# A change to a kernel

A Trainium2 kernel in Tile. Each change is traced through the code before it is run; then its result is given, and at the end why.

## The reference

~~~python
import math
import jax, jax.numpy as jnp
from jax import lax
import numpy as np
D_MODEL = 2048
BATCH = 1
SEQ = 512
DEPTH = 2
HEAD_DIM = 128
H_FOX = 6
H_DSA = 6
H_MEM = 4
D_FOX = H_FOX * HEAD_DIM
D_DSA = H_DSA * HEAD_DIM
D_MEMG = H_MEM * HEAD_DIM
D_MIX = D_FOX + D_DSA + D_MEMG
IDX_HEADS = 16
IDX_DIM = 64
INDEX_TOPK = 256
N_MEM = 256
Q_BLOCK = 128
ROPE_THETA = 10000.0
LN_EPS = 1e-5
ALPHA = (2 * DEPTH) ** 0.25
BETA = (8 * DEPTH) ** -0.25
NEG = -1e30
SPLITS = (
    D_FOX, D_FOX, D_FOX, D_FOX, H_FOX,
    D_DSA, D_DSA, D_DSA, D_DSA,
    IDX_HEADS * IDX_DIM, IDX_DIM, IDX_HEADS,
    D_MEMG, D_MEMG,
)
N_IN = sum(SPLITS)
kernel_name = "hybrid_fox_dsa_memory_deepnorm"
def rope(x, pos):
    d = x.shape[-1]
    half = d // 2
    inv_freq = ROPE_THETA ** (-jnp.arange(half, dtype=jnp.float32) / half)
    ang = pos.astype(jnp.float32)[:, None] * inv_freq[None, :]
    cos = jnp.cos(ang)[None, :, None, :].astype(x.dtype)
    sin = jnp.sin(ang)[None, :, None, :].astype(x.dtype)
    x1, x2 = x[..., :half], x[..., half:]
    return jnp.concatenate([x1 * cos - x2 * sin, x2 * cos + x1 * sin], axis=-1)
def to_blocks(a):
    b, s = a.shape[0], a.shape[1]
    return jnp.moveaxis(a.reshape(b, s // Q_BLOCK, Q_BLOCK, *a.shape[2:]), 1, 0)
def from_blocks(a):
    a = jnp.moveaxis(a, 0, 1)
    return a.reshape(a.shape[0], a.shape[1] * a.shape[2], *a.shape[3:])
def fox_attention(q, k, v, cum_logf):
    b, s, h, d = q.shape
    scale = d ** -0.5
    key_pos = jnp.arange(s)
    c_keys = jnp.transpose(cum_logf, (0, 2, 1))
    q_pos = key_pos.reshape(s // Q_BLOCK, Q_BLOCK)
    def one_block(args):
        qb, cb, tb = args
        sc = jnp.einsum('bqhd,bkhd->bhqk', qb, k).astype(jnp.float32) * scale
        sc = sc + (jnp.transpose(cb, (0, 2, 1))[:, :, :, None] - c_keys[:, :, None, :])
        causal = tb[:, None] >= key_pos[None, :]
        sc = jnp.where(causal[None, None], sc, NEG)
        p = jax.nn.softmax(sc, axis=-1).astype(v.dtype)
        return jnp.einsum('bhqk,bkhd->bqhd', p, v)
    out = lax.map(one_block, (to_blocks(q), to_blocks(cum_logf), q_pos))
    return from_blocks(out)
def dsa_attention(q, k, v, q_idx, k_idx, w_idx):
    b, s, h, d = q.shape
    topk = min(INDEX_TOPK, s // 4)
    scale = d ** -0.5
    idx_scale = IDX_DIM ** -0.5
    key_pos = jnp.arange(s)
    q_pos = key_pos.reshape(s // Q_BLOCK, Q_BLOCK)
    def one_block(args):
        qb, qib, wb, tb = args
        rel = jax.nn.relu(jnp.einsum('bqhi,bki->bqhk', qib, k_idx).astype(jnp.float32) * idx_scale)
        score = jnp.einsum('bqhk,bqh->bqk', rel, wb.astype(jnp.float32))
        causal = tb[:, None] >= key_pos[None, :]
        score = jnp.where(causal[None], score, NEG)
        _, sel = lax.top_k(score, topk)
        valid = sel <= tb[None, :, None]
        kg = jax.vmap(lambda kk, ii: kk[ii])(k, sel)
        vg = jax.vmap(lambda vv, ii: vv[ii])(v, sel)
        sc = jnp.einsum('bqhd,bqkhd->bhqk', qb, kg).astype(jnp.float32) * scale
        sc = jnp.where(jnp.transpose(valid, (0, 1, 2))[:, None], sc, NEG)
        p = jax.nn.softmax(sc, axis=-1).astype(vg.dtype)
        return jnp.einsum('bhqk,bqkhd->bqhd', p, vg)
    out = lax.map(one_block, (to_blocks(q), to_blocks(q_idx), to_blocks(w_idx), q_pos))
    return from_blocks(out)
def memory_attention(q, k_mem, v_mem):
    scale = q.shape[-1] ** -0.5
    sc = jnp.einsum('bshd,bmhd->bhsm', q, k_mem).astype(jnp.float32) * scale
    p = jax.nn.softmax(sc, axis=-1).astype(v_mem.dtype)
    return jnp.einsum('bhsm,bmhd->bshd', p, v_mem)
def layer_norm(z, g, b):
    zf = z.astype(jnp.float32)
    mu = jnp.mean(zf, axis=-1, keepdims=True)
    var = jnp.mean(jnp.square(zf - mu), axis=-1, keepdims=True)
    out = (zf - mu) * lax.rsqrt(var + LN_EPS) * g.astype(jnp.float32) + b.astype(jnp.float32)
    return out.astype(z.dtype)
def hybrid_layer(x, mem, w_in, b_forget, w_mem_kv, w_out, ln_gain, ln_bias):
    b, s, _ = x.shape
    pos = jnp.arange(s)
    h = jnp.einsum('bsd,dn->bsn', x, w_in)
    offsets = np.cumsum(SPLITS)[:-1].tolist()
    (fq, fk, fv, fg, f_logit,
     dq, dk, dv, dg,
     iq, ik, iw,
     mq, mg) = jnp.split(h, offsets, axis=-1)
    heads = lambda t, nh: t.reshape(b, s, nh, HEAD_DIM)
    log_f = jax.nn.log_sigmoid(f_logit.astype(jnp.float32) + b_forget.astype(jnp.float32))
    cum_logf = jnp.cumsum(log_f, axis=1)
    y_fox = fox_attention(heads(fq, H_FOX), heads(fk, H_FOX), heads(fv, H_FOX), cum_logf)
    y_fox = y_fox.reshape(b, s, D_FOX) * jax.nn.silu(fg)
    q_idx = rope(iq.reshape(b, s, IDX_HEADS, IDX_DIM), pos)
    k_idx = rope(ik.reshape(b, s, 1, IDX_DIM), pos)[:, :, 0, :]
    w_idx = iw * (IDX_HEADS ** -0.5)
    y_dsa = dsa_attention(rope(heads(dq, H_DSA), pos), rope(heads(dk, H_DSA), pos), heads(dv, H_DSA),
                          q_idx, k_idx, w_idx)
    y_dsa = y_dsa.reshape(b, s, D_DSA) * jax.nn.silu(dg)
    kv = jnp.einsum('bmd,dn->bmn', mem, w_mem_kv)
    k_mem, v_mem = jnp.split(kv, 2, axis=-1)
    m = mem.shape[1]
    y_mem = memory_attention(heads(mq, H_MEM), k_mem.reshape(b, m, H_MEM, HEAD_DIM),
                             v_mem.reshape(b, m, H_MEM, HEAD_DIM))
    y_mem = y_mem.reshape(b, s, D_MEMG) * jax.nn.silu(mg)
    y = jnp.concatenate([y_fox, y_dsa, y_mem], axis=-1)
    y = jnp.einsum('bsn,nd->bsd', y, w_out)
    return layer_norm(ALPHA * x + y, ln_gain, ln_bias)
def setup_inputs(seed: int = 0) -> dict:
    key = jax.random.key(seed)
    ks = jax.random.split(key, 8)
    x = jax.random.normal(ks[0], (BATCH, SEQ, D_MODEL), jnp.float32)
    mem = jax.random.normal(ks[1], (BATCH, N_MEM, D_MODEL), jnp.float32)
    w_in = jax.random.normal(ks[2], (DEPTH, D_MODEL, N_IN), jnp.float32) * D_MODEL ** -0.5
    b_forget = 3.0 + 0.5 * jax.random.normal(ks[3], (DEPTH, H_FOX), jnp.float32)
    w_mem_kv = jax.random.normal(ks[4], (DEPTH, D_MODEL, 2 * D_MEMG), jnp.float32) * D_MODEL ** -0.5
    w_out = jax.random.normal(ks[5], (DEPTH, D_MIX, D_MODEL), jnp.float32) * (D_MIX ** -0.5) * BETA
    ln_gain = 1.0 + 0.05 * jax.random.normal(ks[6], (DEPTH, D_MODEL), jnp.float32)
    ln_bias = 0.02 * jax.random.normal(ks[7], (DEPTH, D_MODEL), jnp.float32)
    return {"x": x, "mem": mem, "w_in": w_in, "b_forget": b_forget, "w_mem_kv": w_mem_kv,
            "w_out": w_out, "ln_gain": ln_gain, "ln_bias": ln_bias}
def reference(x, mem, w_in, b_forget, w_mem_kv, w_out, ln_gain, ln_bias):
    h = x
    for l in range(DEPTH):
        h = hybrid_layer(h, mem, w_in[l], b_forget[l], w_mem_kv[l], w_out[l], ln_gain[l], ln_bias[l])
    return h
_drawn_inputs = setup_inputs
def setup_inputs(seed=0):
    import zlib
    import numpy as np
    out = dict(_drawn_inputs(seed))
    spreads = {}
    factors = {'mem': 3.724, 'b_forget': 22.944, 'w_mem_kv': 3.653}
    for name, (base, spread) in spreads.items():
        noise = np.random.default_rng([zlib.crc32(name.encode()), seed]).standard_normal(out[name].shape)
        drawn = base * np.exp(spread * noise) if base else spread * noise
        out[name] = __import__('jax').numpy.asarray(drawn.astype(out[name].dtype))
    for name, factor in factors.items():
        out[name] = (out[name] * factor).astype(out[name].dtype)
    return out
~~~

## The kernel

This version passes the check below. Parts that the changes do not touch are left out, as marked.

~~~python
import math
from contextlib import ExitStack
import numpy as np
import concourse.bass as bass
import concourse.tile as tile
from concourse import mybir
from concourse._compat import with_exitstack
from concourse.masks import make_identity
F32 = mybir.dt.float32
F32R = mybir.dt.float32r
AF = mybir.ActivationFunctionType
ALU = mybir.AluOpType
AX = mybir.AxisListType
P = 128
DM = 2048
SEQ = 512
# ... lines 17 to 19 left out
HD = 128
H_FOX, H_DSA, H_MEM = 6, 6, 4
NH = H_FOX + H_DSA + H_MEM
# ... lines 23 to 28 left out
TAKEN = -3e38
SCALE = HD ** -0.5
FQ, FK, FV, FG, FL = 0, 768, 1536, 2304, 3072
DQ, DK, DV, DG = 3078, 3846, 4614, 5382
IQ, IK, IW, MQ, MG = 6150, 7174, 7238, 7254, 7766
PACK = {0: (0, 0, 128), 1: (1, 0, 256), 2: (0, 128, 384), 3: (2, 0, 512)}
# ... lines 35 to 41 stand in the diff
    "P7": ("a", "S3", "T3", ((1, 1, -1),)),
    "Q4": ("a", "A22", "T4", ((1, 0, 1),)),
    "P2": ("b", "A12", (1, 0), ((0, 0, 1),)),
    "Q6": ("c", "S2", "T2", ((1, 0, -1),)),
    "Q5": ("c", "S1", "T1", ((1, 1, 1),)),
    "Q3": ("c", "S4", (1, 1), ((0, 1, 1),)),
# ... lines 48 to 54 stand in the diff
VAL_CHAIN = {"P1": "d", "P7": "a", "Q6": "a", "Q4": "a", "P2": "b", "Q5": "c", "Q3": "c"}
VAL_OPENS = ("P1", "P7", "P2", "Q5")
VAL_ENDS = ("P1", "Q4", "P2", "Q3")
GROWN = {"Q6": ("P7", (0, 0)), "Q4": ("Q6", (1, 0))}
def layer_chunks(l):
    out = [("small", l, 0, None)]
    for j in range(8):
        out.append(("iq", l, j, IQ + j * P))
# ... lines 63 to 69 stand in the diff
    for dc in range(4):
        for g in range(4):
            out.append(("out", l, dc, g))
    return out
def all_chunks():
    out = []
    for l in range(DEPTH):
        out += [("mv", l, 0, g) for g in range(4)]
        out += [("mk", l, j, j * HD) for j in range(H_MEM)]
        out += layer_chunks(l)
    return out
def stream():
# ... lines 82 to 84 left out
    def product(kind, l, name, pair, gs=(0, 1)):
        right = PRODUCTS[name][2]
        for g in gs:
            if kind == "val" and name in GROWN:
                of, step = GROWN[name]
                src = ("grown", (of, where[kind, l, 2 * pair + step[1], 2 * step[0] + g]))
            elif isinstance(right, str):
                src = ("sum", (kind, l, right, pair, g))
            else:
                src = ("wall", where[kind, l, 2 * pair + right[1], 2 * right[0] + g])
            out.append(({"val": "vs"}.get(kind, kind), l, (name, pair), g, src))
    for i, c in enumerate(wall):
        kind, l, j = c[:3]
        if kind == "out":
            if c == ("out", l, 0, 0):
                for name, pair in OUT_ORDER:
                    product("out", l, name, pair)
        elif kind == "val":
            if c == ("val", l, 0, 0):
                for order in (VAL_FIRST, VAL_SECOND):
                    for pair in range(PAIRS):
                        for name, g in order:
                            product("val", l, name, pair, (g,))
        else:
# ... lines 109 to 116 stand in the diff
    c[0:64] = np.arange(IK, IK + 64)
    c[64:96] = np.tile(np.arange(IW, IW + 16), 2)
    c[96:128] = np.resize(np.arange(FL, FL + H_FOX), 32)
    return c
@with_exitstack
def kernel_body(
    ctx: ExitStack,
# ... lines 124 to 130 left out
    bias: bass.AP,
    gcol_in: bass.AP,
    tabs_in: bass.AP,
    out: bass.AP,
):
    nc = tc.nc
# ... lines 137 to 143 stand in the diff
    ctx.enter_context(tc.manual_schedule())
    count = [0]
    def uid(name):
        count[0] += 1
        return f"{name}_{count[0]}"
    def slot(name, dt=F32, w=512):
        return slots.tile([P, w], dt, tag="s", name=uid(name))
    def bank(name):
        return psum.tile([P, 512], F32, tag="b", name=uid(name))
    def small(name, w, bufs=3):
        return tiny.tile([P, w], F32, tag=name, name=uid(name), bufs=bufs)
    def split(src, hi, lo):
        nc.scalar.activation(hi, src, AF.Copy)
        nc.vector.tensor_tensor(lo, src, hi.bitcast(F32), op=ALU.subtract)
# ... lines 158 to 167 left out
    for i, (kind, l, j, g, (how, key)) in enumerate(chunks):
        if how == "grown":
            grows[place[kind, l, (key[0], j[1]), g]] = i
    def load_w(i, pieces=1):
        if i < len(chunks) and chunks[i][4][0] != "grown":
            raw[i] = raws.tile([P, DM], F32, tag="raw", name=uid("raw"))
            w = DM // pieces
            kind, key = chunks[i][4]
            src = wall[key] if kind == "wall" else sums[key]
# ... lines 177 to 187 left out
    def split_w(n, pieces=1, between=None):
        i, h = divmod(n, 2)
        if i < len(chunks):
            if last_half(i) and n < 2 * len(chunks) - 3:
                parts[n] = []
                for c in range(2):
                    hi, lo = slot("wh", F32R), slot("wl", F32R)
                    split(raw[i][:, h * 1024 + c * 512:h * 1024 + (c + 1) * 512], hi, lo)
                    parts[n].append((hi, lo))
# ... lines 197 to 200 left out
            for c in range(pieces):
                r = slice(c * w, (c + 1) * w)
                split(raw[i][:, h * 1024 + c * w:h * 1024 + (c + 1) * w], hi[:, r], lo[:, r])
# ... lines 204 to 208 left out
            if h:
                t = raw.pop(i)
# ... lines 211 to 217 left out
    def split_mem(j):
        hi, lo = slot("memh", F32R), slot("meml", F32R)
        split(mem_raw.pop(j), hi, lo)
# ... lines 221 to 226 left out
    def split_x(k):
        hi, lo = slot("xh", F32R), slot("xl", F32R)
        split(x_raw.pop(k), hi, lo)
# ... lines 230 to 233 left out
    load_mem(6)
    load_mem(7)
    ident = consts.tile([P, P], F32, name="ident")
    make_identity(nc, ident)
    warm = psum.tile([P, 512], F32, tag="b", name="warm")
    for n in range(18):
# ... lines 240 to 253 stand in the diff
    where = {c: i for i, c in enumerate(all_chunks())}
    def pool_waits():
        mark, seen = small("mark", 1), small("seen", 1)
        nc.vector.tensor_copy(mark, mhalf)
        nc.gpsimd.tensor_tensor(seen, mark, mhalf, op=ALU.mult)
    SUM_STEPS = {"T1": ((0, 0), (0, 1)), "T3": ((0, 1), (1, 1)), "T2": ("T1", (1, 1)),
                 "T4": ("T2", (1, 0))}
    def block(kind, l, pair, g, step):
        return wall[where[kind, l, 2 * pair + step[1], 2 * step[0] + g]]
    def add_weights(key, src):
        nc.gpsimd.dma_start(sums[key], src, accum_op=ALU.add, max_dma_last_dim=4 * DM)
    def weight_sums(kind, l, names, pairs):
        for name in names:
            for n, step in enumerate(SUM_STEPS[name]):
                for pair in pairs:
                    for g in range(2):
                        key = (kind, l, name, pair, g)
                        if isinstance(step, str):
                            src = sums[kind, l, step, pair, g]
                        else:
                            src = block(kind, l, pair, g, step)
                        pool_waits()
                        if n:
                            add_weights(key, src)
                        else:
                            sums[key] = dram.tile([P, DM], F32, name=uid("sum"))
                            nc.gpsimd.dma_start(sums[key], src)
                        yield
    def paced(gen, steps=2):
# ... lines 283 to 289 stand in the diff
            while now != (l, "heads"):
                yield 1
            yield from paced(weight_sums("out", l, ("T3", "T1", "T2", "T4"), range(2)))
    crow_d = [dram.tile([H_FOX, SEQ], F32, name=f"crow{l}") for l in range(DEPTH)]
    v_d = {(j, st): dram.tile([P, 512], F32, name=f"v{j}{st}") for j in range(2 * PAIRS)
           for st in range(4)}
    x1_d = dram.tile([SEQ, DM], F32, name="x1")
    active = []
    now = (0, "index")
    before = []
    def begin(gen, wait=0, last=False, whole=False, but=None):
        active.append([wait, gen, last, whole, but])
    def tick(kind=None, half=False):
        for a in sorted(active, key=lambda a: a[2]):
# ... lines 304 to 308 left out
            try:
                a[0] = (next(a[1]) or 1) - 1
            except StopIteration:
                active.remove(a)
    def run_all():
        while active:
# ... lines 315 to 328 stand in the diff
                ys[kh, t, i] = slot("y")
            c = slice(t * 256, (t + 1) * 256)
            nc.vector.scalar_tensor_tensor(ys[kh, t, i][:, e * 256:(e + 1) * 256], po[:, c], 0.5,
                                           g[:, c], op0=ALU.mult, op1=ALU.mult)
    def mem_head(l, j):
        q, km = qs.pop(("m", j)), kmem.pop((l, j))
        k2 = (km[:, 0:256], km[:, 256:512])
        ps = [bank("sm"), bank("sm")]
        for qb in range(4):
            product(ps[qb // 2][:, (qb % 2) * 256:(qb % 2 + 1) * 256],
                    tuple(a[:, qb * P:(qb + 1) * P] for a in q), k2, True, True)
# ... lines 340 to 357 left out
        for m in range(2):
            tp = bank("ptm")
            for qb in range(4):
                c = (qb % 2) * 256 + m * P
                nc.tensor.transpose(tp[:, qb * P:(qb + 1) * P], pr[qb // 2][:, c:c + P], ident)
            hi, lo = slot("pth", F32R), slot("ptl", F32R)
            split(tp, hi, lo)
            pt.append((hi, lo))
# ... lines 366 to 369 left out
        po = bank("po")
        for m in range(2):
            product(po, tuple(a[:, j * P:(j + 1) * P] for a in vm[m]), pt[m], m == 0, m == 1)
        heads_out(H_FOX + H_DSA + j, ("m", j), po)
    def rope(ps, cos, sin, pairs, rows, name):
        t1, t2 = slot(name), slot(name)
        nc.vector.tensor_tensor(t1[:rows], ps[:rows], cos[:rows], op=ALU.mult)
        for a, b, n in pairs:
            nc.vector.tensor_tensor(t2[a:a + n], ps[b:b + n], sin[b:b + n], op=ALU.mult)
        nc.vector.tensor_tensor(t1[:rows], t1[:rows], t2[:rows], op=ALU.add)
# ... lines 380 to 385 stand in the diff
        nc.vector.tensor_tensor(t1[:rows, c], ps[:rows, c], cos_i[:rows, c], op=ALU.mult)
        nc.vector.tensor_tensor(t2[:rows, c], t2[:rows, c], sin_i[:rows, c], op=ALU.mult)
        eng.tensor_tensor(t1[:rows, c], t1[:rows, c], t2[:rows, c], op=ALU.subtract)
        return t1
    HALVES = ((0, 64, 64), (64, 0, 64))
    QUARTERS = ((0, 32, 32), (32, 0, 32), (64, 96, 32), (96, 64, 32))
    idx = {}
    forget = {}
    def small_work(l, sm):
        yield 1
        tp = bank("iwt")
        for qb in range(4):
            nc.tensor.transpose(tp[:, qb * P:(qb + 1) * P], sm[:, qb * P:(qb + 1) * P], ident)
        tq = tp.rearrange("p (a b) -> p a b", a=4)
        iw = small("iw", 64, bufs=2)
# ... lines 401 to 403 left out
        w = 4 * H_FOX
        x, e, d, s, s2, q = (small(c, w, bufs=2) for c in ("lx", "le", "ld", "ls", "lt", "lq"))
        nc.vector.tensor_copy(x.rearrange("p (a b) -> p a b", a=4), tq[:, :, 96:96 + H_FOX])
# ... lines 407 to 422 left out
        tp = bank("lft")
        for qb in range(4):
            nc.tensor.transpose(tp[:H_FOX, qb * P:(qb + 1) * P],
                                q[:, qb * H_FOX:(qb + 1) * H_FOX], ident)
        r = slice(0, H_FOX)
        ones, crow = slot("ones"), slot("crow")
        nc.gpsimd.memset(ones[r], 1.0)
        nc.vector.tensor_tensor_scan(crow[r], ones[r], tp[r], 0.0, op0=ALU.mult, op1=ALU.add)
        nc.gpsimd.dma_start(crow_d[l], crow[r])
        yield 3
        tp = bank("cqt")
        for qb in range(4):
            nc.tensor.transpose(tp[:, qb * H_FOX:(qb + 1) * H_FOX],
                                crow[r, qb * P:(qb + 1) * P], ident[r, r])
        cq = small("cq", w, bufs=2)
        nc.scalar.activation(cq, tp[:, :w], AF.Copy, scale=1 / SCALE)
        forget["cq"] = cq
    cks, biases = {}, {}
    def load_ck(l, h):
        cks[h] = slot("ck")
        nc.sync.dma_start(cks[h], bass.AP(tensor=crow_d[l].tensor, offset=crow_d[l].offset + h * SEQ,
                                          ap=[[0, P], [1, SEQ]]))
    def forget_bias(l, h):
        ck = cks.pop(h)
        bt = biases[h] = [slot("bt", w=w) for w in BANK_W]
        for qb in range(4):
            b, off, w = PACK[qb]
            c = qb * H_FOX + h
            nc.gpsimd.tensor_scalar(bt[b][:, off:off + w], ck[:, :w], -1 / SCALE,
                                    forget["cq"][:, c:c + 1], op0=ALU.mult, op1=ALU.add)
            d = bt[b][:, off + w - P:off + w]
            nc.gpsimd.affine_select(out=d, in_=d, compare_op=ALU.is_ge, fill=NEG, base=0,
                                    pattern=[[-1, P]], channel_multiplier=1)
        yield 1
    def index_scores(l):
# ... lines 458 to 460 left out
        for h in range(IDX_HEADS):
            st = idx.pop(("q", h))
            ps = [bank("ix") for _ in range(3)]
# ... lines 464 to 488 left out
        masks[l] = acc
    def top_keys(l):
        acc = masks[l]
        for qb in (1, 2, 3):
            b, off, w = PACK[qb]
            a = acc[b][:, off:off + w]
            for n in range(TOPK // 8):
# ... lines 496 to 503 stand in the diff
        key = (kind, h)
        if kind == "f":
            bt = pr = biases.pop(h)
        q, k = qs.pop(key), ks.pop(key)
        ps = [bank("s") for _ in range(3)]
        for qb in (3, 1, 0, 2):
            b, off, w = PACK[qb]
            product(ps[b][:, off:off + w], tuple(a[:, qb * P:(qb + 1) * P] for a in q),
                    tuple(a[:, :w] for a in k), True, True)
        if kind == "d":
            assert l in chosen
            bt = masks[l]
# ... lines 516 to 532 left out
        before.append(probabilities)
        yield 2
        tp = [bank("pt") for _ in range(3)]
        for kt in range(4):
            tb, toff = PT_PACK[kt]
            for qb in range(kt, 4):
                b, off, w = PACK[qb]
                nc.tensor.transpose(tp[tb][:, toff + (qb - kt) * P:toff + (qb - kt + 1) * P],
                                    pr[b][:, off + kt * P:off + (kt + 1) * P], ident)
        pt = []
        for b in range(3):
            w = PT_W[b]
            hi, lo = slot("pth", F32R, w), slot("ptl", F32R, w)
# ... lines 546 to 552 stand in the diff
        po = bank("po")
        for kt in range(4):
            tb, toff = PT_PACK[kt]
# ... lines 556 to 562 stand in the diff
    def early_operands():
        for i in range(4):
            operand("A11", i, ys[0, 0, i])
            if i % 2:
                yield 1
        yield 1
# ... lines 569 to 574 left out
    def late_operands():
        for i in range(4):
            t = ys.pop((0, 1, i))
# ... lines 578 to 582 left out
        for i in range(4):
            operand("A22", i, ys.pop((1, 1, i)))
            yield 1
        for i in range(4):
            t = ys.pop((0, 0, i))
            nc.vector.tensor_tensor(t, t, ys["S2", i], op=ALU.subtract)
            operand("S1", i, t)
            yield 1
        for i in range(4):
            operand("A12", i, ys[1, 0, i])
            t = ys.pop((1, 0, i))
            nc.vector.tensor_tensor(t, t, ys.pop(("S2", i)), op=ALU.subtract)
# ... lines 595 to 597 left out
    vx, vleft, vraw = {}, {}, {}
    def x_block(t, kh, i, e, part):
        return xT[8 * kh + 2 * i + e][part].bitcast(F32)[:, t * 256:(t + 1) * 256]
    def val_sum(name, i, terms, into=None):
        sums = {t: vx.get((t, i), into) for t, _, _ in terms if isinstance(t, str)}
# ... lines 603 to 612 left out
        hi, lo = vleft[name, i] = slot("vxh", F32R), slot("vxl", F32R)
        nc.scalar.activation(hi, vx[name, i], AF.Copy)
    def val_lo(name, i):
        hi, lo = vleft[name, i]
        nc.vector.tensor_tensor(lo, vx.pop((name, i)), hi.bitcast(F32), op=ALU.subtract)
    def val_operands():
# ... lines 619 to 627 left out
            val_lo("S3", i)
            yield 1
        for i in range(4):
            hi, lo = vleft["S2", i] = slot("vxh", F32R), slot("vxl", F32R)
            nc.scalar.activation(hi, vx["S2", i], AF.Copy, scale=-1.0)
            yield 1
# ... lines 634 to 639 stand in the diff
            elif n < 8:
                val_sum("S4", n - 4, ((a12, 0, add), ("S2", 0, sub), (a12, 1, add)),
                        vx.pop(("S2", n - 4)))
            yield 1
            if n == 4:
                yield from wait_for("Q6")
            if n:
                name, i = (("S1", n - 1), ("S4", n - 5))[n > 4]
                val_lo(name, i)
# ... lines 649 to 654 stand in the diff
            yield 1
    def val_left(name, i, e, st):
        if name in ("A11", "A12", "A22"):
            t, kh = int(name[1]) - 1, int(name[2]) - 1
            c = t * 256 + st * P
            return tuple(a[:, c:c + P] for a in xT[8 * kh + 2 * i + e])
        c = e * 256 + st * P
        return tuple(a[:, c:c + P] for a in vleft[name, i])
    def val_out(name, pair, ps):
        if pair == PAIRS - 1:
            val_done.append(name)
            for k in [k for k in vleft if k[0] == PRODUCTS[name][1]]:
                del vleft[k]
        j = 2 * pair
        for st in range(2):
            m1, m7 = ("M1", pair, st), ("M7", pair, st)
            if name in ("P1", "P7"):
                d = vraw[m1 if name == "P1" else m7] = slot("vraw")
                nc.scalar.activation(d, ps[st], AF.Copy)
            elif name == "P2":
                d = slot("vraw")
                nc.vector.tensor_tensor(d, ps[st], vraw[m1], op=ALU.add)
                begin(store_v(d, (j, st)), 1)
            elif name == "Q6":
                d, e = slot("vraw"), vraw.pop(m7)
                nc.vector.scalar_tensor_tensor(d, ps[st], -1.0, vraw[m1], op0=ALU.mult,
                                               op1=ALU.subtract)
                nc.vector.tensor_tensor(e, e, d, op=ALU.add)
                begin(store_v(d, (j + 1, 2 + st)), 1)
                begin(store_v(e, (j + 1, st)), 1)
            elif name == "Q4":
                d = vraw.pop(m1)
                nc.vector.tensor_tensor(d, d, ps[st], op=ALU.add)
                begin(store_v(d, (j, 2 + st)), 1)
            else:
                d = slot("vraw")
                nc.scalar.activation(d, ps[st], AF.Copy)
                begin(store_v(d, (j + 1, st + 2 * (name == "Q5")), True), 1)
    def store_v(t, key, add=False):
        if add:
            nc.gpsimd.dma_start(v_d[key], t, accum_op=ALU.add)
# ... lines 696 to 720 stand in the diff
                vs[j].append((hi, lo))
            if n > -2:
                yield 1
    z, stats = {}, {}
    def load_res(l, st, dc):
        z[st, dc] = slot("z")
        src = x_in if l == 0 else x1_d
        nc.gpsimd.dma_start(z[st, dc], src[st * P:(st + 1) * P, dc * 512:(dc + 1) * 512])
    def norm_stats(st):
        mv, rs = small("mv", 2, bufs=4), small("rs", 1, bufs=4)
        nc.vector.bn_aggr(mv, stats.pop(st).rearrange("p (a b) -> p a b", a=8))
# ... lines 732 to 745 left out
    def next_x():
# ... lines 747 to 751 left out
        for k in range(KT):
            c, o = divmod(k, 4)
            tp = bank("xt")
            for st in range(4):
                nc.tensor.transpose(tp[:, st * P:(st + 1) * P], z[st, c][:, o * P:(o + 1) * P], ident)
            xf, hi, lo = slot("xf"), slot("xh", F32R), slot("xl", F32R)
            nc.scalar.activation(xf, tp, AF.Identity, bias=gcol[:, 1, k:k + 1],
# ... lines 759 to 765 left out
        for c in range(4):
            for st in range(4):
                nc.gpsimd.dma_start(x1_d[st * P:(st + 1) * P, c * 512:(c + 1) * 512], z.pop((st, c)))
                if st % 2:
                    yield 1
    def residual_rows(l):
        tiles = [(st, c) for c in range(4) for st in range(4)]
        t = {}
        for n in range(len(tiles) + 1):
            if n:
                st, c = tiles[n - 1]
                d = t.pop(n - 1)
# ... lines 778 to 790 left out
    def residual(st, dc, ps, sign=1, c=slice(0, 512), last=False):
        t = z[st, dc][:, c]
        op = ALU.add if sign > 0 else ALU.subtract
        if (st, dc) not in terms:
# ... lines 795 to 798 left out
        if last:
            if st not in stats:
                stats[st] = small("stats", 8 * 6, bufs=4)
# ... lines 802 to 808 left out
    def finish(st):
# ... lines 810 to 812 left out
        for c in range(4):
            yield 1
            t = z.pop((st, c))
# ... lines 816 to 819 left out
    def finish_at_once(st):
        mv, rs = norm_stats(st)
        t = [z.pop((st, c)) for c in range(4)]
# ... lines 823 to 835 left out
    def rows_product(ps, st, some, start, stop, more=False, c=slice(0, 512)):
        for k, (y, e, w) in enumerate(some):
            r = slice(e * 256 + st * P, e * 256 + (st + 1) * P)
            product(ps[:, c], tuple(a[:, r] for a in y), tuple(a[:, c] for a in w),
                    start and k == 0, stop and k == len(some) - 1, more)
    def weight_cols(n, kk):
        return tuple(a[:, kk * P:(kk + 1) * P] for a in parts[n])
    first = {l: min(i for i, c in enumerate(chunks) if c[1] == l) for l in range(DEPTH)}
    for i, (kind, l, j, col, _) in enumerate(chunks):
        late = last_half(i)
        if kind == "out":
            step = OUT_ORDER.index(j)
            name, pair = j
            chain, aname, _, targets = PRODUCTS[name]
            opens = name in ("P1", "P2", "Q6")
            if col == 0:
                if opens:
                    chains[chain, pair] = [bank("z"), bank("z")]
                zs = chains[chain, pair]
                for st, dc in RES_LOADS.get(step, ()):
                    load_res(l, st, dc)
                if step == 2:
                    begin(late_operands())
        elif kind == "vs":
            name, pair = j
            aname = PRODUCTS[name][1]
            opens = name in VAL_OPENS
            if col == 0:
                if opens:
                    chains[VAL_CHAIN[name], pair] = [bank("v"), bank("v")]
            zs = chains[VAL_CHAIN[name], pair]
        elif kind == "mv":
            if col == 0:
                out_ps = {m: bank("v") for m in range(2)}
        else:
            ps = bank("c")
        for h in range(2):
            n = 2 * i + h
            if h == 0 and i > 0:
# ... lines 875 to 879 left out
                elif i == 7:
# ... lines 881 to 887 left out
            if kind == "out" and late:
                for e, w in enumerate(parts[n]):
                    kept.append((left[aname, 2 * col + h], e, w))
                    rows_product(zs[0], 0, kept[-1:], len(kept) == 1, h == col == e == 1, not opens)
                if h == col == 1:
                    residual(0, (2, 3)[name == "Q3"], zs[0], last=True)
                if len(kept) == 16:
# ... lines 895 to 897 left out
                    for c in (0, 256):
                        ps = bank("z")
# ... lines 900 to 903 left out
            elif kind == "out":
                for st in range(2):
                    for e in range(2):
                        r = slice(e * 256 + st * P, e * 256 + (st + 1) * P)
                        product(zs[st], tuple(a[:, r] for a in left[aname, 2 * col + h]),
                                tuple(a[:, e * 512:(e + 1) * 512] for a in parts[n]),
                                opens and col == h == e == 0,
                                col == h == e == 1, not opens)
            elif kind == "vs":
                for st in range(2):
                    for e in range(2):
                        product(zs[st], val_left(aname, 2 * col + h, e, st),
                                tuple(a[:, e * 512:(e + 1) * 512] for a in parts[n]),
                                opens and col == h == e == 0, col == h == e == 1, not opens)
            elif kind == "mv":
                for m in range(2):
                    for nn in range(2):
                        k = 4 * col + 2 * h + nn
                        c = (k % 2) * 256 + m * P
                        product(out_ps[m], tuple(a[:, c:c + P] for a in memT[k // 2]),
                                tuple(a[:, nn * 512:(nn + 1) * 512] for a in parts[n]),
                                k == 0, k == KT - 1)
            elif kind == "mk":
                for kk in range(8):
# ... lines 928 to 930 left out
                    product(ps[:, :256], weight_cols(n, kk), tuple(a[:, c:c + 256] for a in m),
                            k == 0, k == KT - 1)
            else:
                cols = slice(P if kind == "iq" else 0, SEQ)
                for kk in range(8):
                    k = 8 * h + kk
                    product(ps[:, cols], weight_cols(n, kk), tuple(a[:, cols] for a in xT[k]),
# ... lines 938 to 943 stand in the diff
        if kind == "mk":
# ... lines 945 to 950 stand in the diff
                hi, lo = slot("vh", F32R), slot("vl", F32R)
                split(out_ps[m], hi, lo)
                vmem[l].append((hi, lo))
        elif kind in ("mq", "fq", "fk"):
            hi, lo = slot("qh", F32R), slot("ql", F32R)
            split(ps, hi, lo)
            (ks if kind == "fk" else qs)[kind[0], j] = (hi, lo)
        elif kind in ("dq", "dk"):
            t = rope(ps, cos_d, sin_d, HALVES, P, "rope")
            hi, lo = slot("qh", F32R), slot("ql", F32R)
            split(t, hi, lo)
            (ks if kind == "dk" else qs)["d", j] = (hi, lo)
        elif kind == "mg":
            gate(("m", j), ps)
        elif kind == "vs":
            if col == 1:
                val_out(name, pair, zs)
                if name in VAL_ENDS:
                    del chains[VAL_CHAIN[name], pair], zs
        elif kind == "small":
            sm = slot("sm")
            nc.scalar.activation(sm, ps, AF.Copy)
            r = slice(96, 96 + H_FOX)
# ... lines 974 to 981 left out
            begin(small_work(l, sm))
            if l > 0:
                begin(residual_rows(l), last=True)
        elif kind == "iq":
            t = index_rope(ps, P, P, nc.gpsimd)
            for e in range(2):
                s = slot("iqs", F32R)
                r, o = (slice(0, 64), slice(64, 128)) if e == 0 else (slice(64, 128), slice(0, 64))
                c = slice(P, SEQ)
                nc.scalar.activation(s[r, c], t[r, c], AF.Copy)
                nc.vector.tensor_tensor(s[o, c], t[r, c], s.bitcast(F32)[r, c], op=ALU.subtract)
# ... lines 993 to 1002 stand in the diff
                begin(all_sums(), whole=True)
        if kind == "mq" and j == 0:
            now = (l, "mem")
        if kind == "vs":
# ... lines 1007 to 1030 stand in the diff
            first_difference(j - 2)
        if kind == "dq" and j == H_DSA - 1:
            begin(early_operands())
        if kind == "out":
            a = 2 * step + col
            if l == DEPTH - 1 and a == 18:
# ... lines 1037 to 1043 left out
            if a == 27:
                chains.clear()
        tick(kind)
        if kind == "out" and col == 1 and not late:
            for t, nb, sign in targets:
                for st in range(2):
                    residual(2 * t + st, 2 * pair + nb, zs[st], sign,
                             last=name in ("P2", "Q4", "Q5", "Q3"))
            if l == DEPTH - 1 and j == ("Q5", 1):
                residual(1, 3, zs[1])
                begin(finish(2))
                begin(finish(3), 5)
            if step == 13:
                terms.clear()
                begin(next_x())
                tick()
    run_all()
def rope_tables():
    def one(half):
        inv = (THETA ** (-np.arange(half, dtype=np.float64) / half)).astype(np.float32)
        ang = (np.arange(SEQ, dtype=np.float32)[None, :] * inv[:, None]).astype(np.float32)
        ang = ang.astype(np.float64)
        return np.cos(ang).astype(np.float32), np.sin(ang).astype(np.float32)
    cd, sd = one(64)
    ci, si = one(32)
    tabs = np.stack([
        np.concatenate([cd, cd]), np.concatenate([sd, -sd]),
        np.concatenate([ci, ci, ci, ci]), np.concatenate([si, -si, si, -si]),
    ], axis=1)
    return np.ascontiguousarray(tabs.reshape(P, 4 * SEQ))
def kernel(x, mem, w_in, b_forget, w_mem_kv, w_out, ln_gain, ln_bias):
    import concourse.bacc as bacc
    from concourse.bass_utils import run_bass_kernel_spmd
    x, mem, w_in, b_forget, w_mem_kv, w_out, ln_gain, ln_bias = (
        np.asarray(a) for a in (x, mem, w_in, b_forget, w_mem_kv, w_out, ln_gain, ln_bias))
    chunks = all_chunks()
    wall = np.empty((len(chunks), P, DM), np.float32)
    cols = small_columns()
    for i, (kind, l, j, col) in enumerate(chunks):
        if kind == "out":
            w = w_out[l][:, j * 512:(j + 1) * 512].reshape(NH, P, 512)[list(OUT_GROUPS[col])]
            wall[i].reshape(P, 4, 512)[:] = w.transpose(1, 0, 2)
        elif kind == "mv":
            w = w_mem_kv[l][col * 512:(col + 1) * 512, H_MEM * HD:].reshape(4, P, 512)
            wall[i].reshape(P, 4, 512)[:] = w.transpose(1, 0, 2)
        elif kind == "val":
            w = w_in[l][col * 512:(col + 1) * 512, value_columns(j)].reshape(4, P, 512)
            wall[i].reshape(P, 4, 512)[:] = w.transpose(1, 0, 2)
        else:
            if kind == "small":
                w = w_in[l][:, cols]
            else:
                w = (w_mem_kv if kind == "mk" else w_in)[l][:, col:col + P]
            wall[i].reshape(P, KT, P)[:] = w.reshape(KT, P, P).transpose(1, 0, 2)
    arrays = {
        "wall": wall,
        "xt": np.ascontiguousarray(x[0].T.reshape(KT, P, SEQ).transpose(1, 0, 2)).reshape(P, KT * SEQ),
        "x": np.ascontiguousarray(x[0]),
        "memt": np.ascontiguousarray(mem[0].T.reshape(KT, P, NMEM).transpose(1, 0, 2)).reshape(P, KT * NMEM),
        "bf": np.ascontiguousarray(b_forget.T),
        "gain": np.ascontiguousarray(ln_gain),
        "bias": np.ascontiguousarray(ln_bias),
        "gcol": np.ascontiguousarray(
            np.stack([ln_gain[0].reshape(KT, P), ln_bias[0].reshape(KT, P)]).transpose(2, 0, 1)
        ).reshape(P, 2 * KT),
        "tabs": rope_tables(),
    }
    nc = bacc.Bacc("TRN2", target_bir_lowering=False, num_devices=1)
    args = [nc.dram_tensor(f"in_{n}_dram", a.shape, mybir.dt.from_np(a.dtype), kind="ExternalInput").ap()
            for n, a in arrays.items()]
    args.append(nc.dram_tensor("out_0_dram", (SEQ, DM), F32, kind="ExternalOutput").ap())
# ... lines 1115 to 1117 left out
    return np.asarray(r.results[0]["out_0_dram"]).reshape(1, SEQ, DM)
~~~

## The check

Each version is built for the chip and then run in the instruction-level simulator with its race detector on. The run must end, and the outputs must be finite and agree with the reference within bounds. A version can fail by a data race, a semaphore race, a deadlock, NaN or inf, wrong values, a read of memory that it has not written, or a refusal by the build. The simulator fills memory that was never written with NaN and refuses most reads of bytes that still belong to an earlier tile. Tile gives a tile its slot at its first write; tiles of one tag take their slots in the order in which the code first writes them, while other ready work may be reordered; a deadlock over slots is found when the kernel is built.

## Change 1, to the kernel above

~~~diff
--- before.py
+++ after.py
@@ -35,7 +35,14 @@
 BANK_W = (512, 256, 512)
 PT_PACK = {0: (0, 0), 1: (1, 0), 3: (1, 384), 2: (2, 0)}
 PT_W = (512, 512, 256)
-OUT_GROUPS = ((12, 13, 14, 15), (0, 1, 2, 3), (4, 5, 6, 7), (8, 9, 10, 11))
+HEADS = (("f", 0), ("f", 4), ("f", 5), ("f", 1), ("d", 0), ("d", 1), ("f", 2), ("d", 2), ("d", 3),
+         ("f", 3), ("d", 4), ("d", 5))
+EARLY = 4
+HEAD_CHUNKS = ([(c, h) for h in range(EARLY, H_FOX) for c in ("fq", "fk")]
+               + [(c, h) for h in range(H_DSA) for c in ("dq", "dk")])
+def head_number(key):
+    return key[1] + {"f": 0, "d": H_FOX, "m": H_FOX + H_DSA}[key[0]]
+OUT_GROUPS = ((12, 13, 14, 15), *(tuple(head_number(k) for k in HEADS[i:i + 4]) for i in (0, 4, 8)))
 ORDER = [n for g in OUT_GROUPS for n in g]
 PRODUCTS = {
     "P1": ("a", "A11", (0, 0), ((0, 0, 1), (0, 1, -1))),
@@ -48,7 +55,8 @@
 }
 OUT_ORDER = (("P1", 0), ("P1", 1), ("P7", 0), ("P7", 1), ("Q6", 0), ("Q6", 1), ("Q4", 0), ("Q4", 1),
              ("Q5", 0), ("Q5", 1), ("P2", 0), ("Q3", 0), ("P2", 1), ("Q3", 1))
-PAIRS = 3
+PAIRS = 4
+VALUES, GATES = 2, 5
 VAL_FIRST = (("P1", 0), ("P1", 1), ("P7", 0), ("P7", 1), ("P2", 0), ("Q6", 0), ("Q6", 1), ("P2", 1),
              ("Q4", 0), ("Q4", 1))
 VAL_SECOND = (("Q5", 0), ("Q5", 1), ("Q3", 0), ("Q3", 1))
@@ -63,7 +71,7 @@
     for j in range(H_MEM):
         out += [("mq", l, j, MQ + j * HD), ("mg", l, j, MG + j * HD)]
     out += [("val", l, j, g) for j in range(2 * PAIRS) for g in range(4)]
-    for h in range(H_FOX):
+    for h in range(EARLY, H_FOX):
         out += [("fq", l, h, FQ + h * HD), ("fk", l, h, FK + h * HD)]
     for h in range(H_DSA):
         out += [("dq", l, h, DQ + h * HD), ("dk", l, h, DK + h * HD)]
@@ -109,8 +117,10 @@
             out.append((*c, ("wall", i)))
     return out
 def value_columns(j):
-    c = np.concatenate([np.arange(b, b + n * HD) for b, n in
-                        ((FV, H_FOX), (DV, H_DSA), (FG, H_FOX), (DG, H_DSA))])
+    c = [np.arange(b, b + EARLY * HD) for b in (FQ, FK)]
+    for starts in ({"f": FV, "d": DV}, {"f": FG, "d": DG}):
+        c += [np.arange(HD) + starts[k] + h * HD for k, h in HEADS]
+    c = np.concatenate(c)
     return c[j * 512:(j + 1) * 512]
 def small_columns():
     c = np.zeros(P, np.int64)
@@ -137,7 +147,7 @@
     consts = ctx.enter_context(tc.tile_pool(name="consts", bufs=1))
     raws = ctx.enter_context(tc.tile_pool(name="raws", bufs=3))
     whl = ctx.enter_context(tc.tile_pool(name="whl", bufs=4))
-    slots = ctx.enter_context(tc.tile_pool(name="slots", bufs=69))
+    slots = ctx.enter_context(tc.tile_pool(name="slots", bufs=71))
     tiny = ctx.enter_context(tc.tile_pool(name="tiny", bufs=3))
     psum = ctx.enter_context(tc.tile_pool(name="psum", bufs=8, space=bass.MemoryType.PSUM))
     dram = ctx.enter_context(tc.tile_pool(name="dram", bufs=1, space=bass.MemoryType.DRAM))
@@ -240,14 +250,19 @@
         nc.tensor.transpose(warm[:, (n % 4) * P:(n % 4 + 1) * P], ident, ident)
     mhalf = consts.tile([P, 1], F32, name="mhalf")
     nc.gpsimd.memset(mhalf, -0.5)
-    tabs = consts.tile([P, 4, SEQ], F32, name="tabs")
-    cos_d, sin_d, cos_i, sin_i = (tabs[:, i, :] for i in range(4))
+    tabs = consts.tile([P, 2, SEQ], F32, name="tabs")
+    cos_d, sin_d = (tabs[:, i, :] for i in range(2))
     gcol = consts.tile([P, 2, KT], F32, name="gcol")
     bfc = consts.tile([P, DEPTH], F32, name="bfc")
     def load_tables():
         nc.sync.dma_start(bfc[96:96 + H_FOX, :], bf_in)
         nc.sync.dma_start(gcol.rearrange("p a b -> p (a b)"), gcol_in)
-        nc.sync.dma_start(tabs.rearrange("p a b -> p (a b)"), tabs_in)
+        nc.sync.dma_start(tabs.rearrange("p a b -> p (a b)"), tabs_in[:, :2 * SEQ])
+    index_tabs = []
+    def load_index_tables():
+        for c in (2, 3):
+            index_tabs.append(slot("tab"))
+            nc.sync.dma_start(index_tabs[-1], tabs_in[:, c * SEQ:(c + 1) * SEQ])
     split_w(0, 2, lambda: split_mem(0))
     split_w(1, 2, lambda: split_mem(1))
     split_w(2)
@@ -283,7 +298,7 @@
         n = 0
         for _ in gen:
             n += 1
-            yield {"mem": 1 + now[0] * n % 2, "heads": 1 + n % 2, "out": 3}.get(now[1], steps)
+            yield {"mem": 1 + now[0] * n % 2, "heads": 1, "out": 3, "index": 1 + now[0]}.get(now[1], steps)
     def all_sums():
         for l in range(DEPTH):
             yield from paced(weight_sums("val", l, ("T3", "T1"), range(PAIRS)))
@@ -315,14 +330,15 @@
             tick()
     kmem, vmem, gates, qs, ks, vs = {}, {}, {}, {}, {}, {}
     ys, left = {}, {}
-    masks, chosen = {}, set()
+    masks, chosen, making = {}, set(), []
     def gate(key, ps):
         t = slot("tanh")
         nc.scalar.activation(t, ps, AF.Tanh, scale=0.5)
         nc.vector.scalar_tensor_tensor(t, t, 1.0, ps, op0=ALU.add, op1=ALU.mult)
         gates[key] = t
     def heads_out(n, key, po):
-        kh, i, e = ORDER.index(n) // 8, ORDER.index(n) % 8 // 2, n % 2
+        at = ORDER.index(n)
+        kh, i, e = at // 8, at % 8 // 2, at % 2
         g = gates.pop(key)
         for t in range(2):
             if e == 0:
@@ -380,6 +396,7 @@
         return t1
     def index_rope(ps, rows, first, eng):
         t1, t2 = slot("rope"), slot("rope")
+        cos_i, sin_i = index_tabs
         c = slice(first, SEQ)
         for a, b, n in QUARTERS[:rows // 32]:
             nc.scalar.activation(t2[a:a + n, c], ps[b:b + n, c], AF.Copy)
@@ -496,8 +513,9 @@
                 m8 = small("m8", 8)
                 nc.vector.max(m8, a)
                 nc.vector.match_replace(out=a, in_to_replace=m8, in_values=a, imm_value=TAKEN)
-                if n % 2:
-                    yield 1 + n // 2 % 2 if now[1] == "heads" else 1
+                yield 1
+                while making:
+                    yield 1
             nc.vector.tensor_scalar(a, a, TAKEN / 2, NEG, op0=ALU.is_gt, op1=ALU.mult)
         chosen.add(l)
     def attend(l, kind, h):
@@ -546,7 +564,7 @@
             split(tp[b][:, :w], hi, lo)
             pt.append((hi, lo))
         yield 2
-        n = h if kind == "f" else H_FOX + h
+        n = HEADS.index(key)
         v4 = vs[n // 4]
         if n % 4 == 3:
             del vs[n // 4]
@@ -556,7 +574,7 @@
             w, c = SEQ - kt * P, (n % 4) * P
             product(po[:, kt * P:], tuple(a[:, c:c + P] for a in v4[kt]),
                     tuple(a[:, toff:toff + w] for a in pt[tb]), kt == 0, kt == 3)
-        heads_out(n, key, po)
+        heads_out(head_number(key), key, po)
     def operand(name, i, y):
         left[name, i] = slot("yh", F32R), slot("yl", F32R)
         split(y, *left[name, i])
@@ -634,6 +652,7 @@
             nc.vector.scalar_tensor_tensor(lo, vx["S2", i], -1.0, hi.bitcast(F32),
                                            op0=ALU.mult, op1=ALU.subtract)
         yield from wait_for("P7")
+        making.append("S1")
         for n in range(9):
             if n < 4:
                 val_sum("S1", n, ((a11, 0, add), ("S2", 0, sub), (a11, 1, add)))
@@ -649,6 +668,7 @@
             if n < 8:
                 val_hi(*(("S1", n), ("S4", n - 4))[n > 3])
             yield 1
+        making.clear()
     val_done = []
     def wait_for(name):
         while name not in val_done:
@@ -696,25 +716,38 @@
         else:
             nc.gpsimd.dma_start(v_d[key], t)
         yield 1
+    def load_head(key, j, c):
+        t = vraw[key] = slot("vraw")
+        for st in range(4):
+            nc.sync.dma_start(t[:, st * P:(st + 1) * P], v_d[j, st][:, c * HD:(c + 1) * HD])
     def load_gate(key):
-        n = key[1] + (H_FOX if key[0] == "d" else 0)
-        c = n % 4 * HD
-        t = vraw["g", key] = slot("vraw")
-        for st in range(4):
-            nc.sync.dma_start(t[:, st * P:(st + 1) * P], v_d[PAIRS + n // 4, st][:, c:c + HD])
-    def gate_head(key):
-        t = vraw.pop(("g", key))
-        tp = bank("gt")
+        n = HEADS.index(key)
+        load_head(("g", key), GATES + n // 4, n % 4)
+    def turned(key, name):
+        t = vraw.pop(key)
+        tp = bank(name)
         for st in range(4):
             nc.tensor.transpose(tp[:, st * P:(st + 1) * P], t[:, st * P:(st + 1) * P], ident)
-        gate(key, tp)
+        return tp
+    def gate_head(key):
+        gate(key, turned(("g", key), "gt"))
         yield 1
+    def load_qk(h):
+        for j in range(2):
+            load_head(("qk"[j], h), j, h)
+    def qk_head(h):
+        for name, to in (("q", qs), ("k", ks)):
+            tp = turned((name, h), "qk")
+            hi, lo = slot("qh", F32R), slot("ql", F32R)
+            split(tp, hi, lo)
+            to["f", h] = (hi, lo)
+            yield 1
     def split_v(j):
         vs[j] = []
         for n in range(-2, 4):
             if n + 2 < 4:
                 t = vraw[j, n + 2] = slot("vraw")
-                nc.sync.dma_start(t, v_d[j, n + 2])
+                nc.sync.dma_start(t, v_d[VALUES + j, n + 2])
             if n >= 0:
                 hi, lo = slot("vh", F32R), slot("vl", F32R)
                 split(vraw.pop((j, n)), hi, lo)
@@ -938,6 +971,8 @@
                             k == 0, k == KT - 1)
             del parts[n]
             if h == 0:
+                while before:
+                    before.pop(0)()
                 tick(kind, kind in ("out", "vs"))
         while before:
             before.pop(0)()
@@ -945,6 +980,8 @@
             t = slot("kmem", F32R)
             split(ps[:, :256], t[:, 0:256], t[:, 256:512])
             kmem[l, j] = t
+            if j == 3:
+                load_index_tables()
         elif kind == "mv" and col == 3:
             vmem[l] = []
             for m in range(2):
@@ -993,10 +1030,12 @@
                 idx["q", 2 * j + e] = s
             if j == 3:
                 begin(index_scores(l), 2, last=True, but="vs")
+            if j == 7:
+                index_tabs.clear()
         if kind == "mg":
             begin(mem_head(l, j), whole=True)
         if kind in ("fk", "dk"):
-            begin(attend(l, kind[0], j), 1, whole=True)
+            begin(attend(l, kind[0], j), 1 + ((kind, j) in (("dk", 0), ("dk", 2), ("dk", 4))), whole=True)
         if kind == "small":
             now = (l, "index")
             if l == 0:
@@ -1007,24 +1046,48 @@
             now = (l, "values")
         if kind == "mg" and j == 0:
             begin(val_operands(), 2, last=True)
-        if kind == "vs" and (name, pair, col) == ("Q5", 0, 1):
+        if kind == "vs" and (name, pair, col) == ("Q6", 0, 1):
             begin(top_keys(l), whole=True)
+        if kind == "vs" and (name, col) == ("Q3", 1) and pair > 0:
+            if pair == 1:
+                load_ck(l, 0)
+                load_qk(0)
+            elif pair == 2:
+                begin(split_v(0), 1)
+                begin(qk_head(0), 4)
+                begin(forget_bias(l, 0), 2)
+            elif pair == 3:
+                load_ck(l, 4)
+                load_gate(("f", 0))
+                begin(gate_head(("f", 0)), 3)
+                begin(attend(l, "f", 0), 1, whole=True)
         if kind == "vs" and (name, pair, col) == ("Q3", PAIRS - 1, 1):
             chains.clear()
             val_done.clear()
-            load_ck(l, 0)
         if kind == "out" and step == col == 0:
             now = (l, "out")
-        if kind == "fq" and j == 0:
+        if kind == "fq" and j == EARLY:
             now = (l, "heads")
-        if (kind, j) in (("fk", 0), ("fk", 4), ("dk", 2)):
-            begin(split_v((j + 3) // 4 if kind == "fk" else 2))
+        if (kind, j) in (("dk", 0), ("dk", 3)):
+            begin(split_v(1 if j == 0 else 2))
+        h, turn = divmod(HEAD_CHUNKS.index((kind, j)) + 2, 4) if (kind, j) in HEAD_CHUNKS else (0, 0)
+        if 1 <= h < EARLY:
+            if turn == 0:
+                load_ck(l, h)
+                load_gate(("f", h))
+                load_qk(h)
+            elif turn == 1:
+                begin(qk_head(h))
+                begin(forget_bias(l, h))
+            elif turn == 2:
+                begin(gate_head(("f", h)))
+                begin(attend(l, "f", h), 1, whole=True)
         if kind in ("fq", "dq"):
             load_gate((kind[0], j))
         if kind in ("fk", "dk"):
             begin(gate_head((kind[0], j)))
-        if kind == "fk" and j + 1 < H_FOX:
-            load_ck(l, j + 1)
+        if (kind, j) == ("fq", 4):
+            load_ck(l, 5)
         if kind == "fq":
             begin(forget_bias(l, j), 1)
         if kind == "dq" and j >= 2:
~~~

### Trace

1. Hunks in order.
- `HEADS`, `EARLY`, `HEAD_CHUNKS`, `head_number`: new head order, and `OUT_GROUPS` follows it.
- `PAIRS` 3 to 4; `VALUES, GATES = 2, 5`; fq/fk chunks only for heads 4 and 5; `value_columns` starts with q and k of fox heads 0 to 3.
- `slots` 69 to 71; `tabs` halves; the index tables move into two "s" slots.
- `paced` rates; `making`; `heads_out` parity; `index_rope` reads `index_tabs`.
- `top_keys` yields every round and pauses on `making`.
- `attend` takes `n` from `HEADS`; `load_head`, `turned`, `qk_head`; `split_v` offset.
- `before` is also emptied at half chunk; table load at mk 3, dropped at iq 7; new start points for heads.

2. Columns. `value_columns` has 4·128 for q, 4·128 for k, 12·128 values, 12·128 gates: 4096 = 8·512 = 2·PAIRS blocks. Block 0 is q, 1 is k, 2 to 4 values, 5 to 7 gates, matching `VALUES, GATES`. `v_d` has `range(2 * PAIRS)` blocks. Indices agree.

3. Output order. `OUT_GROUPS` becomes (12,13,14,15), (0,4,5,1), (6,7,2,8), (9,3,10,11). The host gathers `w_out` rows by the same tuples, and `heads_out` uses `ORDER.index(n)`. Does an odd position ever finish before its even partner, whose run creates `ys`? Starts are: f0 after Q3 pair 3, f4 at fk4, f5 at fk5. `divmod(index + 2, 4)` gives turn 2 with h=1 at dq0 (index 4), h=2 at dq2 (8), h=3 at dq4 (12). So the starts run f0,f4,f5,f1,d0,d1,f2,d2,d3,f3,d4,d5, exactly `HEADS`.

The added wait could swap neighbours. With two ticks per chunk and dk0's end as tick 0, and counting only the printed yields, the last stages fall at f1 3, d0 6, d1 9, f2 11, d2 14, d3 17, f3 19, d4 24, d5 30 (the half ticks of `out` chunks skip `whole` entries). The order holds, so `ys` exists each time, and `vs[n // 4]` is deleted only at f1, d2 and d5, each last of its group.

4. Is `vs` complete at its reader? `split_v` needs five resumptions. `split_v(1)` starts at dk0, done at tick 4; d0 reads at 6. `split_v(2)` starts at dk3 (tick 12), done at 16; d3 reads at 17. `split_v(0)` starts a pair earlier, several chunks before f0 reads. All are in time.

5. Are blocks of `v_d` stored in code before they are loaded? The second order runs Q5, Q3 per pair.
- q and k of head 0 (blocks 0, 1) load at Q3 of pair 1, four chunks after Q3 of pair 0 began its last accumulating store with wait 1.
- Block 2 comes from P2 and Q4 of pair 1, finished in the first order; `split_v(0)` starts at Q3 pair 2.
- Block 5 is the odd block of pair 2; `load_gate(("f", 0))` runs at Q3 pair 3, four chunks later.
- Block 7, the last accumulated, is first loaded for d3 at dq3; block 3 at dk0.

Accumulating DMAs must have landed before another access, as the Trainium skill's DMA page warns. Tile tracks these tiles and inserts the completion waits, since the load follows the store in code.

6. Operands of head 0. `qk_head(0)` starts at Q3 pair 2 with wait 4. Counting pessimistically one tick per chunk, q is split at the end of Q3 pair 3 and k one tick later. `attend` starts there with wait 1, behind `qk_head` in `active` (stable sort), so k is written first. `load_ck(l, 0)` precedes `forget_bias` by a pair. `gate_head` with wait 3 lands two ticks ahead of the final stage. For h=1: loads at fq5, splits at fk5's tick and dq0's half tick, attend begun at dq0. The same spacing repeats for 2 and 3. `cks`: 0 at pair 1, 4 at pair 3, 5 at fq4, others at turn 0; each precedes its pop.

7. Reassigned `h`. `h, turn = divmod(...)` overwrites the inner loop's `h` after that loop; printed code below does not read it afterwards. Closed.

8. `turned`: TensorE reads an SBUF tile and `ident`, writes fp32 to PSUM in four 128-column pieces; `split` reads PSUM through ScalarE and VectorE into SBUF. Both are legal, with one PSUM input each.

9. Index tables. Written at mk 3, before `small` and iq, the index chunks; list cleared at iq 7 and refilled in layer 1, so unpacking two items works each time. `cos_d`, `sin_d` remain tables 0 and 1, and `tabs_in[:, :2 * SEQ]` matches [128, 1024].

10. Space. `tabs` gives back 2·512·4 = 4096 bytes per partition; two slots add 2·2048 = 4096. Net zero. While the tables live, 69 slots remain, as before.

11. Slot deadlock. The new load is around Q3 pair 2 to Q5 pair 3: xT 32, masks 3, mem ys 4, S1 and S4 16, together 55. Adding q/k raw 2, bias 3, split values 4, raw values 2, Q5 outputs 2 gives 68 of 71. The last reads of S1, by `Q5` of pair 3, then return its eight slots before q/k splits and the rest of v. It is tight, with other residents in omitted lines, so this total cannot be closed, but no overrun shows.

12. `top_keys`. TOPK is 128, by the reference's `min(256, 512 // 4)`: 16 rounds for 3 blocks, 48 yields, then `chosen`. It starts at Q6 pair 0; 33 chunks of the first order and 16 of the second follow, 49. `making` is on from P7 of pair 3 for 18 yields of `val_operands`; at two ticks a chunk that is about 9 chunks. About 40 resumptions are left even at one per chunk, plus around 14 ticks until d0's scores. 54 exceeds 49, so `assert l in chosen` holds with small slack. The pause ends, since `val_operands` never waits on `top_keys`. Whether `masks[l]` exists by Q6 rests on omitted tick lines; `index_scores` has twelve chunks before the values.

13. Weight sums. Val T3 and T1 over four pairs take 32 steps; layer 0 has sixteen index and memory chunks, up to 32 ticks at rate one, and T3's 16 come first while T1 is needed far later. Output sums take 32 steps: sixteen head chunks, 32 ticks at the new rate 1. T3 leads, so P7 finds both parts. The rates match the new counts.

14. `before` emptied earlier: the probabilities still run after their scores and before the transposes two ticks on.

15. `first_difference` at dq4 and dq5 would touch pairs (f0,f4), (f5,f1), finished by tick 3 of dk0; `early_operands` starts at dq5. Its body is partly omitted; the printed positions fit.

16. Weighing: no certain fault appears. The riskiest new access is the load of q/k and gate blocks soon after accumulating stores, closed by the `Q3` pair lag plus Tile's tracking. Residual risks are a slot deadlock in steps 11, then the `chosen` assertion. The forecast is a pass.

Verdict before the run: it passes the check (chance of passing: 77 in 100).

### Result

The version passed the check.

## Why change 1 passed

A near version gave wrong values:

~~~text
output 0 (1, 512, 2048): relative error 4.006e-02 (under 2e-2 is asked for); farthest at (0, 6, 757): -2.296475648880005 for -1.1763707399368286
~~~

From that version to this one:

~~~diff
--- before.py
+++ after.py
@@ -972,4 +972,6 @@
             del parts[n]
             if h == 0:
+                while before:
+                    before.pop(0)()
                 tick(kind, kind in ("out", "vs"))
         while before:
@@ -979,5 +981,5 @@
             split(ps[:, :256], t[:, 0:256], t[:, 256:512])
             kmem[l, j] = t
-            if j == 2:
+            if j == 3:
                 load_index_tables()
         elif kind == "mv" and col == 3:
@@ -1050,5 +1052,4 @@
             if pair == 1:
                 load_ck(l, 0)
-                load_gate(("f", 0))
                 load_qk(0)
             elif pair == 2:
@@ -1058,5 +1059,6 @@
             elif pair == 3:
                 load_ck(l, 4)
-                begin(gate_head(("f", 0)), 1)
+                load_gate(("f", 0))
+                begin(gate_head(("f", 0)), 3)
                 begin(attend(l, "f", 0), 1, whole=True)
         if kind == "vs" and (name, pair, col) == ("Q3", PAIRS - 1, 1):
~~~

The fragile place is the first load of a gate block. `load_gate(("f", 0))` reads block `GATES + 0` = 5, the odd block of pair 2. `Q6` of pair 2 gives that block its first contents. `Q5` and `Q3` of pair 2 then add the rest through `store_v(d, (j + 1, st + 2 * (name == "Q5")), True)`, so it is final only after `Q3` of pair 2. Here the load stands under `pair == 3`, four chunks after `Q3` of pair 2 began its stores.

The near version called it under `pair == 1`, before any chunk of `Q5` or `Q3` of pair 2. The load then comes first in code, so Tile's dependencies order the additions behind it: no race, no unwritten bytes, only a finite gate lacking its last product. Rows 0 to 255 lack `Q3`, rows 256 to 511 lack `Q5`. The message, relative error 4.006e-02 with the farthest element at row 6, fits; it names no tensor, so the link comes from the code. `load_qk(0)` may stay at pair 1, because blocks 0 and 1 belong to pair 0.

The deciding rule is the code's own: tracking follows program order, and a block must have received all its products before it is loaded.

On a chip. No chip run of this version is shown, and a pass in the simulator leaves that open.

The trace in hindsight. The forecast was right. Step 5 decided it: it names block 5 as the odd block of pair 2, places its load at `Q3` of pair 3, four chunks after the last accumulating store began, and step 16 names that lag as the closing line. One detail of step 5 is false: at `dq3` the code runs `load_gate(("f", h))` with `h` = 3 before `load_gate((kind[0], j))`, so block 7 is first loaded for f3, not d3; the chunk it names is right, and nothing rests on the difference. Recounted: the order of the head stages in step 3, 48 yields against 49 chunks in step 12, and 32 sum steps in step 13 all stand. Step 11's slot total and step 12's `masks` and tick rates rested on left-out lines; so did the body in step 15. The pass settles the slot deadlock and the `chosen` assertion for this build.

To carry over. When a load of a DRAM block built up by accumulating stores is moved or added in Tile, map its index to the last product that adds to it and check that this store precedes the load in code; dependency tracking will faithfully order a load that is written too early.
